# A change to a kernel

A Trainium2 kernel in Tile. Each change is traced through the code before it is run; then its result is given, and at the end why.

## The inputs

From the reference program:

~~~python
D_MODEL = 1024
BATCH = 1
SEQ = 512
DEPTH = 1
CTX_LEN = 256
GRID_W = 64
N_SUB = 3
N_MOD = 3 * N_SUB
FFN_HIDDEN = 2816
GLA_HEADS = 4
GLA_DK = 128
GLA_DV = 256
GLA_KEY = GLA_HEADS * GLA_DK
GLA_VAL = GLA_HEADS * GLA_DV
GLA_RANK = 16
GLA_TAU = 16.0
GLA_CHUNK = 64
LRU_WIDTH = 1024
LRU_BLOCKS = 8
LRU_BW = LRU_WIDTH // LRU_BLOCKS
LRU_C = 8.0
CONV_K = 4
EPS = 1e-6
IN_SIZES = (GLA_KEY, GLA_KEY, GLA_VAL, GLA_VAL, GLA_RANK, GLA_RANK,
            LRU_WIDTH, LRU_WIDTH, D_MODEL, D_MODEL)
IN_WIDTH = 2 * GLA_KEY + 2 * GLA_VAL + 2 * GLA_RANK + 2 * LRU_WIDTH + 2 * D_MODEL
kernel_name = "hybrid_gla_rglru_macaron_prefix_block"
_drawn_inputs = setup_inputs
def setup_inputs(seed: int = 0) -> dict:
    key = jax.random.key(seed)
    ks = jax.random.split(key, 32)
    nrm = jax.random.normal
    D = D_MODEL
    p = (jax.random.uniform(ks[25], (DEPTH, 2, LRU_WIDTH), minval=0.9, maxval=0.999)) ** (1.0 / LRU_C)
    return {
        "x": nrm(ks[0], (BATCH, SEQ, D)),
        "c": nrm(ks[1], (BATCH, D)),
        "ctx": nrm(ks[2], (BATCH, CTX_LEN, D)),
        "c_ctx": nrm(ks[3], (D,)),
        "w_ada": nrm(ks[4], (DEPTH, D, N_MOD * D)) * (0.5 * D ** -0.5),
        "b_ada": nrm(ks[5], (DEPTH, N_MOD * D)) * 0.02,
        "norm_w": 1.0 + 0.05 * nrm(ks[6], (DEPTH, N_SUB, D)),
        "ffn1_wi": nrm(ks[7], (DEPTH, D, 2 * FFN_HIDDEN)) * D ** -0.5,
        "ffn1_wo": nrm(ks[8], (DEPTH, FFN_HIDDEN, D)) * FFN_HIDDEN ** -0.5,
        "ffn2_wi": nrm(ks[9], (DEPTH, D, 2 * FFN_HIDDEN)) * D ** -0.5,
        "ffn2_wo": nrm(ks[10], (DEPTH, FFN_HIDDEN, D)) * FFN_HIDDEN ** -0.5,
        "w_in": nrm(ks[11], (DEPTH, D, IN_WIDTH)) * D ** -0.5,
        "gla_fup": nrm(ks[12], (DEPTH, 2, GLA_RANK, GLA_KEY)) * GLA_RANK ** -0.5,
        "gla_fb": nrm(ks[13], (DEPTH, 2, GLA_KEY)) * 0.1,
        "gla_norm_w": 1.0 + 0.05 * nrm(ks[14], (DEPTH, GLA_DV)),
        "conv_w": nrm(ks[15], (DEPTH, CONV_K, LRU_WIDTH)) * CONV_K ** -0.5,
        "conv_b": nrm(ks[16], (DEPTH, LRU_WIDTH)) * 0.02,
        "lru_wr": nrm(ks[17], (DEPTH, 2, LRU_BLOCKS, LRU_BW, LRU_BW)) * LRU_BW ** -0.5,
        "lru_br": nrm(ks[18], (DEPTH, 2, LRU_WIDTH)) * 0.02,
        "lru_wi": nrm(ks[19], (DEPTH, 2, LRU_BLOCKS, LRU_BW, LRU_BW)) * LRU_BW ** -0.5,
        "lru_bi": nrm(ks[20], (DEPTH, 2, LRU_WIDTH)) * 0.02,
        "lru_lam": jnp.log(p) - jnp.log1p(-p),
        "w_out_gla": nrm(ks[21], (DEPTH, GLA_VAL, D)) * GLA_VAL ** -0.5,
        "w_out_lru": nrm(ks[22], (DEPTH, LRU_WIDTH, D)) * LRU_WIDTH ** -0.5,
        "w_o": nrm(ks[23], (DEPTH, D, D)) * D ** -0.5,
        "final_norm_w": 1.0 + 0.05 * nrm(ks[24], (D,)),
    }
def setup_inputs(seed=0):
    import zlib
    import numpy as np
    out = dict(_drawn_inputs(seed))
    spreads = {}
    factors = {'gla_fup': 3.137,
     'gla_fb': 8.0,
     'gla_norm_w': 8.0,
     'lru_br': 64.0,
     'lru_bi': 37.34,
     'conv_b': 3.064}
    for name, (base, spread) in spreads.items():
        noise = np.random.default_rng([zlib.crc32(name.encode()), seed]).standard_normal(out[name].shape)
        drawn = base * np.exp(spread * noise) if base else spread * noise
        out[name] = __import__('jax').numpy.asarray(drawn.astype(out[name].dtype))
    for name, factor in factors.items():
        out[name] = (out[name] * factor).astype(out[name].dtype)
    return out
~~~

## The kernel

This version passes the check below. Parts that the changes do not touch are left out, as marked.

~~~python
from contextlib import ExitStack, contextmanager
from itertools import chain, cycle
import concourse.bass as bass
import concourse.tile as tile
from concourse import mybir
from concourse.masks import make_identity
from concourse._compat import with_exitstack
F32 = mybir.dt.float32
F32R = mybir.dt.float32r
I32 = mybir.dt.int32
AF = mybir.ActivationFunctionType
ALU = mybir.AluOpType
# ... lines 13 to 15 left out
P = 128
D = 1024
KT = D // P
SEQ = 512
CTX = 256
TOK = SEQ + CTX
# ... lines 22 to 26 left out
CH = 64
TAU = 16.0
EPS = 1e-6
O_Q, O_K, O_V, O_G, O_FD, O_XL, O_YL, O_GA, O_GB = 0, 512, 1024, 2048, 3072, 3104, 4128, 5152, 6176
class Block:
# ... lines 32 to 36 left out
        self.banks = ctx.enter_context(ExitStack())
# ... lines 38 to 41 left out
    def n(self, s):
        self.uid += 1
        return f"{s}_{self.uid}"
    def psum(self, pairs):
        self.banks.close()
        self.pairs = pairs
        pool = lambda n: self.banks.enter_context(self.tc.tile_pool(name=self.n("ps"), bufs=n, space=PSUM, reuse_waits="tile"))
# ... lines 49 to 54 left out
        return self.pss.tile([P, 512], F32, tag="sm", name=self.n("sm"))
    def split(self, hi, lo, src, eng=None):
        nc = self.nc
        if eng == "v":
            nc.vector.tensor_copy(hi, src)
        else:
            nc.scalar.copy(hi, src)
        rest = lambda: (nc.gpsimd if eng == "p" else nc.vector).tensor_tensor(out=lo, in0=src, in1=hi.bitcast(F32), op=ALU.subtract)
        if self.rests is None:
            rest()
        else:
            self.rests.append(rest)
    def rest(self, n=1):
        for _ in range(n):
            self.rests.pop(0)()
    @contextmanager
    def in_order(self):
# ... lines 72 to 78 stand in the diff
                if e in last:
                    self.tc.add_manual_dep(i, last[e], mybir.DependencyInfo(mybir.DependencyClass.NoSync, mybir.DependencyReason.DATA),
                                           reason="in_order")
                last[e] = i.name
    def load_raw(self, parts, kts):
        out = []
        for k in range(0, kts, 4):
            n = min(4, kts - k)
            pool, bufs = next(self.raw_pools)
            raw = pool.tile([P, 4, 256], F32, tag="raw", name=self.n("raw"), bufs=bufs)
            at = 0
            for w, r0, c0, w_cols in parts:
                src = w[r0 + k * P : r0 + (k + n) * P, c0 : c0 + w_cols].rearrange("(kt p) n -> p kt n", p=P)
                self.nc.sync.dma_start(out=raw[:, :n, at : at + w_cols], in_=src)
                at += w_cols
            out.append(raw)
        return out
    def ring(self):
        pool, bufs = next(self.piece_pools)
        t = lambda k: pool.tile([P, 512], F32R, tag="w" + k, name=self.n("w" + k), bufs=bufs)
        return t("h"), t("l")
    def load_w(self, parts, kts=KT, room=None):
        raw = self.load_raw(parts, kts)
        width = sum(p[3] for p in parts)
        out = []
        for k in range(0, kts, 2):
            h, l = (t.rearrange("p (k n) -> p k n", k=2) for t in (room or self.ring)())
            self.split(h[:, :, :width], l[:, :, :width], raw[k // 4][:, k % 4 : k % 4 + 2, :width])
            out.append((h, l))
        return out
    def stream(self, items):
        self.items = list(items)
        self.nitem = 0
        self.pending, self.live, self.rings = [], [], []
        self.held = 0
# ... lines 114 to 119 stand in the diff
        self.piece_pools, self.raw_pools = (cycle([(r[0], r[k]) for r in self.rings for _ in range(r[k])]) for k in (1, 2))
    def fetch(self, more=0):
        if self.budget is not None:
            self.budget += more
        while self.nitem < len(self.items) and self.budget != 0:
            n, make = self.items[self.nitem]
            if n == 0:
                if not self.held:
                    return
                self.held -= 1
            elif n > self.room:
                return
            self.nitem += 1
            if self.budget is not None:
                self.budget -= 1
            self.room -= n
            self.pending.append((n, make()))
    def next_w(self):
        self.fetch()
        n, w = self.pending.pop(0)
        self.live.append(n)
        return w
    def done_w(self):
        self.room += self.live.pop(0)
# ... lines 144 to 153 stand in the diff
            h, l = (t.rearrange("p (k n) -> p k n", k=2) for t in self.ring())
            self.split(h, l, raw[:, i % 2 * 2 : i % 2 * 2 + 2, :])
            return h, l
        return [(1, lambda i=i: make(i)) for i in range(4)], load
    def tile_item(self, parts, kts=KT):
        return ((kts + 1) // 2, lambda: self.load_w(parts, kts))
    def kept_item(self, parts):
        def room():
            return tuple(self.kept.tile([P, 512], F32R, tag="k" + k, name=self.n("k" + k), bufs=8) for k in "hl")
        return (0, lambda: self.load_w(parts, room=room))
    def hold(self):
        self.held += 1
        self.fetch()
    def gemm(self, jobs, segs, kts=KT, order=None, shared=False):
        nc = self.nc
        for kt in order or range(kts):
            for n, (ps, w, c0, cols) in enumerate(jobs):
                for i in range(3):
                    wk = w[kt // 2][i // 2][:, kt % 2, c0 : c0 + cols]
                    for s0, width, x in segs:
                        xs = x(kt)[(0, 1, 0)[i]]
# ... lines 175 to 180 left out
                        if shared and kt == 0 and i == 0:
                            if n:
                                self.after(ins, first)
                            first = ins
# ... lines 185 to 188 left out
            t = self.sp.tile([P, 4, P], F32, tag="ws", name=self.n("ws"), bufs=self.sums)
# ... lines 190 to 203 left out
    def half_operands(self, u):
        o = lambda k, t: lambda kt: u(k, t, kt)
        v = lambda j: lambda kt: self.T[j][kt]
        self.hx = [o(0, 0), o(1, 0), v(2), o(1, 1), v(1), v(3), v(0)]
    def half_sums(self, kt, x0, x1, last=None):
        nc, T = self.nc, self.T
        V = nc.vector
        def less(out, x, b, y):
            if b is None:
                V.tensor_tensor(out=out, in0=x, in1=y, op=ALU.subtract)
            else:
                V.scalar_tensor_tensor(out=out, in0=x, scalar=b, in1=y, op0=ALU.add, op1=ALU.subtract)
        (a, ab), (c, cb) = x1
        less(a, a, ab, x0[0])
        less(c, c, cb, a)
        less(x0[0], c, None, x0[0])
        self.split(*T[2][kt], x0[0])
        self.split(*T[1][kt], c)
        (last or V).tensor_tensor(out=c, in0=x0[1], in1=c, op=ALU.subtract)
        return a, c
    def half_gemm(self, N, out, fill):
        nc = self.nc
        banks = []
# ... lines 227 to 263 left out
    def both(self):
        return [self.useg(0), self.useg(1)]
# ... lines 266 to 270 left out
    def columns(self, g, parts):
# ... lines 272 to 274 left out
        rows = g.tile([n, P], F32, name=f"rows_{name}")
        cols = self.const.tile([P, n], F32, name=f"cols_{name}")
        at, out = 0, {}
# ... lines 278 to 281 left out
        def turn():
            ps = self.small()
            nc.tensor.transpose(ps[:, :n], rows, self.ident[:n, :n])
            nc.vector.tensor_copy(cols, ps[:, :n])
        return out, turn
    def setup(self):
# ... lines 288 to 292 left out
        v, turn = self.columns(self.tmp, (
# ... lines 294 to 315 left out
    def setup_rest(self):
        a = self.a
        v, turn = self.columns(self.tmp, (
# ... lines 319 to 336 left out
    def lru_scales(self):
        nc, c = self.nc, self.const
        V = nc.vector
# ... lines 340 to 345 left out
        V.tensor_scalar(out=g, in0=self.lam, scalar1=-1.0, scalar2=None, op0=ALU.mult)
        V.tensor_tensor(out=y, in0=self.lam, in1=g, op=ALU.max)
        V.tensor_scalar(out=y, in0=y, scalar1=100.0, scalar2=None, op0=ALU.min)
# ... lines 349 to 356 left out
        N = 9
        V.tensor_scalar(out=f, in0=y, scalar1=(-1.0) ** N / math.factorial(N), scalar2=None, op0=ALU.mult)
        for j in range(N - 1, 0, -1):
            V.scalar_tensor_tensor(out=f, in0=f, scalar=(-1.0) ** j / math.factorial(j), in1=y, op0=ALU.add, op1=ALU.mult)
        V.scalar_tensor_tensor(out=e, in0=f, scalar=1.0, in1=e, op0=ALU.add, op1=ALU.mult)
        V.tensor_scalar(out=m, in0=e, scalar1=2.0, scalar2=None, op0=ALU.add)
        V.reciprocal(out=m, in_=m)
        V.tensor_tensor(out=m, in0=m, in1=e, op=ALU.mult)
        V.tensor_tensor(out=y, in0=m, in1=m, op=ALU.mult)
        V.tensor_scalar(out=f, in0=y, scalar1=1.0 / 19, scalar2=None, op0=ALU.mult)
        for j in range(17, 2, -2):
            V.scalar_tensor_tensor(out=f, in0=f, scalar=1.0 / j, in1=y, op0=ALU.add, op1=ALU.mult)
        V.scalar_tensor_tensor(out=f, in0=f, scalar=1.0, in1=m, op0=ALU.add, op1=ALU.mult)
        V.tensor_scalar(out=g, in0=g, scalar1=0.0, scalar2=None, op0=ALU.max)
        V.scalar_tensor_tensor(out=g, in0=f, scalar=2.0, in1=g, op0=ALU.mult, op1=ALU.add)
        V.tensor_scalar(out=self.s1, in0=g, scalar1=-8.0, scalar2=None, op0=ALU.mult)
        V.tensor_scalar(out=self.s2, in0=g, scalar1=-16.0, scalar2=None, op0=ALU.mult)
        V.tensor_scalar(out=self.s1n, in0=g, scalar1=8.0, scalar2=None, op0=ALU.mult)
    def ada_parts(self, raw, k):
        t = [self.ap.tile([P, 4, 256], F32R, tag="aw" + j, name=self.n("aw" + j), bufs=3) for j in "hl"]
        self.split(*t, raw[:, 4 * k : 4 * k + 4, :])
        return t
    def ada_first(self, w):
# ... lines 380 to 383 left out
        for kt in range(KT):
            if whole:
                nc.tensor.matmul(ps[:2, :256], self.cs[:, kt, :], w[:, kt, :], start=kt == 0, stop=kt == KT - 1)
            else:
                for i in range(2):
                    nc.tensor.matmul(ps[:4, :256], self.cs4[:, kt, :], w[kt // 4][i][:, kt % 4, :],
                                     start=kt == 0 and i == 0, stop=kt == KT - 1 and i == 1)
# ... lines 391 to 397 stand in the diff
        nc = self.nc
        ps = self.small()
        for j in range(2):
            dst, r = ps[:, 2 * j : 2 * j + 2], rows[:, j * P : (j + 1) * P]
            if rows.shape[0] == 2:
# ... lines 403 to 412 left out
    def ada_load(self, chunk, t, k, bufs=2):
        raw = self.tmp.tile([P, 2, 256], F32, tag="apiece", name=self.n("apiece"), bufs=bufs)
        c0 = chunk * D + t * 256
        self.nc.sync.dma_start(out=raw, in_=self.a["w_ada"][0][k * 256 : (k + 1) * 256, c0 : c0 + 256].rearrange("(kt p) n -> p kt n", p=P))
        return raw
    def ada_mul(self, raw, acc, ns, k):
        nc = self.nc
        for kt in range(2):
# ... lines 421 to 428 left out
    def ada_raw(self, c, t):
        raw = self.ap.tile([P, KT, 256], F32, tag="araw", name=self.n("araw"), bufs=3)
# ... lines 431 to 433 left out
    def ada_gate(self):
        nc, g = self.nc, self.tmp
        raws, parts, cols = [], [], None
        for n in range(18):
            if 0 < n < 17:
# ... lines 439 to 448 left out
                if k == 3:
                    rows = g.tile([4, 256], F32, tag="arow", name=self.n("arow"), bufs=1)
# ... lines 451 to 478 left out
        row = g.tile([4, SEQ], F32, tag="ar", name=self.n("ar"), bufs=1)[:1, :w]
# ... lines 480 to 492 left out
    def ada_rest(self, jobs, extra=None, bufs=2):
# ... lines 494 to 496 left out
        rows = g.tile([32, P], F32, tag="rows", name=self.n("rows"), bufs=1)[:n]
        pieces = [(c, t, k) for c, t in jobs for k in range(4)]
        raws, todo = [], []
# ... lines 500 to 517 left out
        turn = self.setup_rest() if extra else None
# ... lines 519 to 528 left out
        for _ in range(5 if late else 2):
# ... lines 530 to 548 left out
    def sq_acc(self, kt, s, t0=0, w=None):
# ... lines 550 to 572 left out
        self.turn = ins
    def after(self, ins, first):
        self.tc.add_manual_dep(ins.ins, first.ins.name,
# ... lines 576 to 589 left out
        for kt in range(KT):
# ... lines 591 to 595 left out
    def modulate_tile(self, i, s, kt, t0, w, R, x=None):
# ... lines 597 to 603 left out
        if kt in ((2, 5, 7) if i == 2 else ()) and x is None:
# ... lines 605 to 610 left out
        self.high = nc.scalar.activation(hi, t, AF.Identity, bias=b)
        self.mark = nc.vector.scalar_tensor_tensor(out=lo, in0=t, scalar=b, in1=hi.bitcast(F32), op0=ALU.add, op1=ALU.subtract)
        return b
    def begin(self, left, side, token_pool, sums_pool, sums):
        nc, a, g = self.nc, self.a, self.tmp
        V = nc.vector
        self.setup()
        xin = []
        def load(xp, t):
            xin.append(xp.tile([P, D], F32, name=f"xin{t}"))
            nc.sync.dma_start(out=xin[t], in_=a[("x", "ctx")[t // 4]][0][t % 4 * P : (t % 4 + 1) * P, :])
        raw, part, rows, cols = {}, {}, {}, {}
        ss, m, r = (g.tile([P, 8], F32, name="s" + k) for k in "smr")
        R = g.tile([P, TOK], F32, name="R0")
        xs = self.xs = {}
        def get(*k):
            raw[k] = self.ada_raw(*k)
        def halves(*k):
            part.setdefault(k, []).append(self.ada_parts(raw[k], len(part.get(k, ()))))
        def mapped(*k):
            rows[k] = self.ada_first(part.get(k, raw[k]))
        def taken(*k):
            rows[k] = self.ada_rows(rows[k])
        def turned(*k):
            cols[k] = self.ada_turn(rows[k])
        def added(*k):
            self.ada_bias(*k, cols[k])
        def square(out, t, c, sl=slice(0, D)):
            nc.scalar.activation(out, xin[t][:, sl], AF.Square, accum_out=ss[:, c : c + 1])
        turns = {}
        def turn(t, k):
            ps = turns[t, k] = self.small()
            for kt in range(4):
                nc.tensor.transpose(ps[:, kt * P : (kt + 1) * P], xin[t][:, (4 * k + kt) * P : (4 * k + kt + 1) * P], self.ident)
        def keep(t, k):
            dst = (self.h_l, self.h_c)[t // 4][:, 4 * k : 4 * k + 4, t % 4 * P : (t % 4 + 1) * P]
            v = turns[t, k].rearrange("p (k n) -> p k n", n=P)
            if t % 2:
                nc.scalar.copy(dst, v)
            else:
                V.tensor_copy(dst, v)
        def power(t0, n):
            s = slice(t0, t0 + n)
            V.tensor_scalar(out=m[:, s], in0=ss[:, s], scalar1=1.0 / D, scalar2=EPS, op0=ALU.mult, op1=ALU.add)
            nc.scalar.activation(r[:, s], m[:, s], AF.Ln)
            nc.scalar.activation(r[:, s], r[:, s], AF.Exp, scale=-0.5)
        def factors(t0, n, pool):
            s = slice(t0, t0 + n)
            V.tensor_tensor(out=m[:, s], in0=m[:, s], in1=r[:, s], op=ALU.mult)
            V.tensor_tensor(out=m[:, s], in0=m[:, s], in1=r[:, s], op=ALU.mult)
            V.scalar_tensor_tensor(out=r[:, s], in0=m[:, s], scalar=3.0, in1=r[:, s], op0=ALU.subtract, op1=ALU.mult)
            out = []
            for t in range(n):
                out.append(pool.tile([P, P], F32, tag="dg", name=self.n("dg"), bufs=n))
                V.tensor_scalar(out=out[t], in0=self.ident, scalar1=r[:, t0 + t : t0 + t + 1], scalar2=None, op0=ALU.mult)
            return out
        def spread(t0, dgs):
            ps = self.small()
            n = len(dgs)
            for t, dg in enumerate(dgs):
                nc.tensor.matmul(ps[:, t * P : (t + 1) * P], self.ones, dg, start=True, stop=True)
            nc.scalar.copy(R[:, t0 * P : (t0 + n) * P], ps[:, : n * P])
        at = slice(0, SEQ), slice(SEQ, TOK)
        bias = lambda s, kt: self.mod[:, 0, s, kt : kt + 1]
        def normed(s, kt):
            if kt not in xs:
                xs[kt] = self.act.tile([P, TOK], F32, tag="a" + "hl"[kt // 4], name=self.n("x"), bufs=4)
            h = (self.h_l, self.h_c)[s][:, kt, :]
            V.scalar_tensor_tensor(out=xs[kt][:, at[s]], in0=h, scalar=self.amul[:, 0, s, kt : kt + 1], in1=R[:, at[s]], op0=ALU.mult, op1=ALU.mult)
        def high(s, kt):
            nc.scalar.activation(self.u_hi[:, kt, at[s]], xs[kt][:, at[s]], AF.Identity, bias=bias(s, kt))
        def low(s, kt):
            V.scalar_tensor_tensor(out=self.u_lo[:, kt, at[s]], in0=xs[kt][:, at[s]], scalar=bias(s, kt),
                                   in1=self.u_hi[:, kt, at[s]].bitcast(F32), op0=ALU.add, op1=ALU.subtract)
# ... lines 685 to 691 stand in the diff
                    b = self.small()
                    banks[n, s] = [b[:, j * CTX : (j + 1) * CTX] for j in range(2)]
                else:
                    banks[n, s] = [self.small() for _ in range(2)]
# ... lines 696 to 704 stand in the diff
        xp = xl_pool.enter_context(side("xin"))
        sq = xp.tile([P, D], F32, name="sq")
        get(1, 0)
        get(0, 0)
# ... lines 709 to 730 stand in the diff
            turn(1, 0)
            turned(1, 0)
            turn(2, 0)
            turn(3, 0)
            turned(0, 0)
            dgs = factors(0, 4, xp)
            keep(1, 0)
            self.fetch(1)
            keep(3, 0)
            keep(0, 0)
            keep(2, 0)
# ... lines 742 to 752 stand in the diff
            low(0, 0)
            self.rest()
            low(0, 1)
# ... lines 756 to 909 stand in the diff
        items, held = [], []
        for k0, k1 in self.parts[i]:
            for m in range(k0, k1, 2):
                cs = m * P, HID + m * P
# ... lines 914 to 916 left out
                elif i == 0:
                    (g, lg), (u, lu) = (self.piece_items((wi, 0, c, 256)) for c in cs)
                    self.early = lg, lu
                    items += [x for p in zip(g, u) for x in p]
                else:
                    items += [self.tile_item([(wi, 0, c, 256)]) for c in cs]
            held = [self.tile_item([(wo, k0 * P, c, 256)], k1 - k0) for _ in range(2 if k1 == HM else 1) for c in range(0, D, 256)]
        return items + held
    def ffn(self, i, first, tail, fillers, after, between, tail_pool):
        nc = self.nc
        ctx = i == 0
        W = TOK if ctx else SEQ
        N = W // 2
        bufs = max(k1 - k0 for k0, k1 in self.parts[i])
        fill = lambda: next(fillers, None)
        acts, held = [], []
        def silu():
            return self.tmp.tile([P, W], F32, tag="s", name=self.n("s"), bufs=2 if ctx else 3)
        def keep(s):
            acts.append([self.act.tile([P, W], F32R, tag="a" + k, name=self.n("a" + k), bufs=bufs) for k in "hl"])
            self.split(*acts[-1], s)
        def evac_gate(pg):
            s = silu()
            for k, g in zip((0, SEQ), pg):
                w = min(SEQ, W - k)
                self.last_silu = nc.scalar.activation(s[:, k : k + w], g[:, :w], AF.Silu)
            return s
        def evac_up(s, pu):
            for k, u in zip((0, SEQ), pu):
                w = min(SEQ, W - k)
                c = s[:, k : k + w]
                nc.vector.tensor_tensor(out=c, in0=c, in1=u[:, :w], op=ALU.mult)
            keep(s)
        def half_pair(m):
            ss = [silu(), silu()]
# ... lines 952 to 967 left out
        def down(acts, group, each, then=None):
            nk = len(acts)
            segs = []
            for s, t0, w in group:
                sl = slice(s * SEQ + t0, s * SEQ + t0 + w)
                segs.append((sl.start, w, lambda kt, sl=sl: (acts[kt][0][:, sl], acts[kt][1][:, sl])))
            for t in range(4):
                w_ = self.next_w()
                os = [self.wide(W) for _ in range(2)]
# ... lines 977 to 989 left out
                    fill()
                self.done_w()
                if t == 0 and then and not ctx:
                    then()
# ... lines 994 to 1003 stand in the diff
                held.append(lambda acts=tuple(acts): down(acts, [(0, 0, SEQ)] + ([(1, 0, CTX)] if ctx else []), lambda *k: None))
                acts.clear()
        for _ in fillers:
            pass
        self.log_exp(self.last_silu)
        tail_pool()
        then = None
        for group in tail:
            down(acts, [group], after, then)
            then = lambda group=group: between(*group)
# ... lines 1014 to 1026 stand in the diff
        def products(n, segs, order=None):
            if n not in ws:
                ws[n] = self.next_w()
            self.gemm([(out[n][j], ws[n], j * P, P) for j in range(2)], segs, order=order)
        products(0, [self.useg(0, 0, N)])
        R = self.ssq[0, N]
        self.rstd_bcast(R, N, D, R)
        xs, cs = {}, []
        def sums(kt):
            a, c = self.half_sums(kt, [self.x0[kt], self.x0[kt + 4]], [xs[kt], xs[kt + 4]])
            self.split(*self.T[0][kt], a)
            cs.append(c)
        for kt in self.paired:
            x = self.tmp.tile([P, N], F32, tag="x", name=self.n("x"), bufs=8)
            xs[kt] = x, self.modulate_tile(2, 0, kt, N, N, R, x)
        for kt in range(2):
            sums(kt)
        products(1, [self.useg(0, 0, N)])
        for n in range(2):
            products(n, [self.useg(0, N, N)], self.paired)
            self.done_w()
            if n == 0:
                for kt in range(2, 4):
                    sums(kt)
        self.T[3] = [[self.x0p.tile([P, N], F32R, tag="x0", name=self.n("T3"), bufs=KT) for _ in range(2)] for _ in range(4)]
        for kt in range(4):
# ... lines 1053 to 1059 stand in the diff
        th = tmp.tile([96, 2, 512], F32R, tag="fut", name="fut", bufs=1)
        self.fu = self.gx.tile([P, 2, 512], F32R, name="fu")
        with self.tc.issue_after(self.means.ins):
            nc.vector.memset(raw, 0.0)
        for rep in range(4):
            for d in range(2):
                nc.gpsimd.dma_start(out=raw[rep * 32 + d * 16 : rep * 32 + d * 16 + 16, d, :], in_=self.a["gla_fup"][0, d])
        nc.vector.tensor_copy(self.fu, raw)
        nc.vector.tensor_copy(th[64:96], raw[64:96])
        nc.vector.tensor_tensor(out=self.fu[64:96], in0=raw[64:96], in1=th[64:96].bitcast(F32), op=ALU.subtract)
    def fd_weights(self):
        nc = self.nc
        raw = self.load_raw([(self.a["w_in"][0], 0, O_FD, 32)], KT)
        out = []
        for k in range(0, KT, 2):
            h = self.ring()[0].rearrange("p (k n) -> p k n", k=2)
            r = raw[k // 4][:, k % 4 : k % 4 + 2, :32]
            nc.scalar.copy(h[:, :, :96].rearrange("p k (r n) -> p k r n", n=32), r[:, :, None, :].to_broadcast([P, 2, 3, 32]))
            nc.vector.tensor_tensor(out=h[:, :, 96:P], in0=r, in1=h[:, :, :32].bitcast(F32), op=ALU.subtract)
            out.append(h)
        return out
    def fd_products(self, ps, w, seg):
        _, width, x = seg
        for kt in range(KT):
# ... lines 1084 to 1131 left out
        at = 0
# ... lines 1133 to 1152 left out
    def gla_g(self, ps=None):
        nc, g = self.nc, self.tmp
        gs = self.tmpb.tile([P, 2, SEQ], F32, tag="gs", name=self.n("gs"), bufs=1)
# ... lines 1156 to 1170 left out
    def gla_inner(self, dec, v):
# ... lines 1172 to 1182 left out
        for d in range(2):
            qm, km, _ = dec[d]
# ... lines 1185 to 1212 left out
    def gla_outer(self, hd, dec, v, gs, pm, states, meanwhile=iter(())):
# ... lines 1214 to 1223 left out
        sq, s1 = self.tt([SEQ]), self.tt([SEQ])
# ... lines 1225 to 1336 left out
        for _ in fillers:
# ... lines 1338 to 1340 left out
        raw = g.tile([P, 4, P], F32, tag="gwr", name=self.n("gwr"), bufs=1)
# ... lines 1342 to 1352 left out
        rows = SEQ // CH
# ... lines 1354 to 1429 left out
    def lru(self, after):
        nc = self.nc
        self.gate_w = self.lru_gate_w(0)
        xs = self.lru_in(0)
        for t in range(4):
# ... lines 1435 to 1444 left out
            if t < 3:
                xs = self.lru_in(t + 1)
# ... lines 1447 to 1500 left out
        for _ in fillers:
            pass
        return out
    def out_proj(self, mg):
# ... lines 1505 to 1507 left out
        ws = []
        for t0 in (0, SEQ // 2):
# ... lines 1510 to 1512 left out
            for t in range(4):
# ... lines 1514 to 1530 left out
                if t0 and t == 0:
                    self.x0 = [self.x0p.tile([P, w], F32, tag="x0", name=self.n("x0"), bufs=KT) for _ in range(KT)]
# ... lines 1533 to 1581 left out
    def all_items(self):
# ... lines 1583 to 1595 left out
        for t in range(4):
# ... lines 1597 to 1601 left out
            it.append(item([(w_in, 0, O_YL + t * 256, 256)]))
        it.append(item([(w_in, 0, O_GB + 512, 256)]))
        for t in range(4):
            it.append(item([(a["w_out_lru"][0], 0, t * 256, 256)]))
            if t == 0:
                it.append(item([(w_in, 0, O_GB + 768, 256)]))
        for t in range(4):
            it.append((item if t < 2 else self.kept_item)([(a["w_o"][0], 0, t * 256, 256)]))
        it += self.ffn_items(2, a["ffn2_wi"][0], a["ffn2_wo"][0])
        return it
    def run(self, ctx, dump=None):
# ... lines 1613 to 1615 left out
        right = ctx.enter_context(ExitStack())
        rpool = lambda name: right.enter_context(tc.tile_pool(name=name, bufs=1, reuse_waits="tile", side="right"))
        side = lambda name: tc.tile_pool(name=name, bufs=1, reuse_waits="tile", side="right")
        self.ssq = {}
        self.turn = self.tmpb = None
        self.tw, self.tb = SEQ, 2
        self.h_l = self.pers.tile([P, KT, SEQ], F32, name="h_l")
        self.hg = self.const.tile([P, 2, KT], F32, name="hg")
        ada = lambda c, t, n: [(c + k // 4, k % 4) for k in range(t, t + n)]
# ... lines 1625 to 1631 stand in the diff
            def token_pool():
                up = rpool("u1")
# ... lines 1634 to 1646 stand in the diff
                def tail_pool():
                    st.close()
                    right.close()
                    up, self.ucp = rpool("ul"), ExitStack()
                    self.grow(rpool("ring2"), 2, 1)
                    cp = self.ucp.enter_context(tc.tile_pool(name="uc", bufs=1, reuse_waits="tile", side="right"))
                    self.ul_hi, self.ul_lo = (up.tile([P, KT, SEQ], F32R, name="ul_" + k) for k in ("hi", "lo"))
                    self.uc_hi, self.uc_lo = (cp.tile([P, KT, CTX], F32R, name="uc_" + k) for k in ("hi", "lo"))
# ... lines 1655 to 1666 stand in the diff
        with pool("mix") as self.mix:
            self.zg = [self.mix.tile([P, SEQ], F32, tag="g", name=f"zg{k}", bufs=KT) for k in range(KT)]
            with pool("glax") as self.gx:
                with pool("fuw") as fuw:
                    self.gate_weights(fuw)
                with ExitStack() as st:
                    with side("glab") as self.tmpb:
                        with pool("gla") as self.tmp:
                            last = self.gla()
                        self.tmp = st.enter_context(pool("yg"))
                        self.y_first(last)
# ... lines 1678 to 1681 left out
            with pool("zlp") as zp:
                self.zl = [zp.tile([P, SEQ], F32, tag="z", name=f"zl{k}", bufs=KT) for k in range(KT)]
                self.zp = zp
                self.sb, sg = [], ExitStack()
                def after():
                    self.ucp.close()
                    self.sg = sg.enter_context(side("sg"))
# ... lines 1689 to 1699 left out
        with pool("act2") as self.act, pool("ffn2") as self.tmp:
            N = SEQ // 2
            self.T = [[[self.tmp.tile([P, N], F32R, name=f"T{k}{kt}{j}") for j in "hl"] for kt in range(4)] for k in range(3)] + [None]
# ... lines 1703 to 1713 left out
def kernel(**inputs):
# ... lines 1715 to 1721 left out
    for name in _INS:
        a = _np.ascontiguousarray(inputs[name])
        arrays[f"in_{name}_dram"] = a
        args.append(nc.dram_tensor(f"in_{name}_dram", a.shape, _mybir.dt.from_np(a.dtype), kind="ExternalInput").ap())
    for i, (shape, dtype) in enumerate(_OUTS):
        dt = _mybir.dt.from_np(_np.dtype(dtype))
        args.append(nc.dram_tensor(f"out_{i}_dram", shape, dt, kind="ExternalOutput").ap())
# ... lines 1729 to 1733 left out
~~~

## The check

Each version is built for the chip and then run in the instruction-level simulator with its race detector on. The run must end, and the outputs must be finite and agree with the reference within bounds. A version can fail by a data race, a semaphore race, a deadlock, NaN or inf, wrong values, a read of memory that it has not written, or a refusal by the build. The simulator fills memory that was never written with NaN and refuses most reads of bytes that still belong to an earlier tile. Tile gives a tile its slot at its first write; tiles of one tag take their slots in the order in which the code first writes them, while other ready work may be reordered; a deadlock over slots is found when the kernel is built. The race detector takes semaphore waits and drains, with what follows from them, as order. Queue order serves between TensorE's matmuls and transposes, except in the row-tile case below; on another engine it does not order a compute instruction's write after an earlier compute instruction's read, whatever the distance. It also counts as data races, when nothing orders them, two engines on one PSUM bank and 32-partition quadrant, reads included; two matmuls from different row tiles of one tiling mode into one bank and quadrant; and two Pool instructions in which different Q7 cores both read or both write the same 16 partitions, the cores being counted from each operand's start partition. A wait on an engine's compute instruction covers its earlier compute instructions. Most reads of SBUF or PSUM bytes last written under another tensor's name are refused, padding included.

## Change 1, to the kernel above

~~~diff
--- before.py
+++ after.py
@@ -72,7 +72,7 @@
         traced = self.nc.cur_bb.bb.instructions
         n = len(traced)
         yield
-        last = {}
+        last = self.lasts
         for i in traced[n:]:
             e = i.engine
             if e in ORDERED:
@@ -114,6 +114,7 @@
         self.room = 0
         self.budget = 0
         self.rests = None
+        self.lasts = {}
     def grow(self, pool, slots, raws):
         self.rings.append((pool, slots, raws))
         self.room += slots
@@ -144,10 +145,14 @@
         self.fetch()
     def piece_items(self, part):
         raws = {}
+        w, r0, c0, w_cols = part
         def load(k):
             if k not in raws:
-                w, r0, c0, w_cols = part
-                raws[k] = self.load_raw([(w, r0 + 4 * k * P, c0, w_cols)], 4)[0]
+                pool, bufs = next(self.raw_pools)
+                raws[k] = pool.tile([P, 4, 256], F32, tag="raw", name=self.n("raw"), bufs=bufs)
+                for i in range(2):
+                    r = r0 + (4 * i + 2 * k) * P
+                    self.nc.sync.dma_start(out=raws[k][:, 2 * i : 2 * i + 2, :w_cols], in_=w[r : r + 2 * P, c0 : c0 + w_cols].rearrange("(kt p) n -> p kt n", p=P))
             return raws[k]
         def make(i):
             raw = load(i // 2)
@@ -391,7 +396,7 @@
         return ps[:n, :256]
     def ada_rows(self, ps):
         n = ps.shape[0]
-        rows = self.tmp.tile([4, 256], F32, tag="arow", name=self.n("arow"), bufs=3)
+        rows = self.tmp.tile([4, 256], F32, tag="arow", name=self.n("arow"), bufs=2)
         self.nc.scalar.copy(rows[:n], ps)
         return rows[:n]
     def ada_turn(self, rows):
@@ -685,7 +690,7 @@
         def biased(s, kt):
             x = xs[kt][:, at[s]]
             nc.scalar.activation(x, x, AF.Identity, bias=bias(s, kt))
-        banks, w = {}, ([], [])
+        banks, w = {}, ({}, {})
         def bank(n, s):
             if (n, s) not in banks:
                 if s:
@@ -696,9 +701,14 @@
             return banks[n, s]
         def products(n, s, *kts):
             for kt in kts:
-                if len(w[n]) <= kt // 2:
-                    w[n].append(self.next_w())
+                if kt // 2 not in w[n]:
+                    w[n][kt // 2] = self.next_w()
                 self.gemm([(bank(n, s)[j], w[n], j * P, P) for j in range(2)], [(0, *self.useg(s)[1:])], order=[kt], shared=s == 1)
+        def done(n):
+            for _ in range(n):
+                self.done_w()
+        araw = ExitStack()
+        self.ap = araw.enter_context(left("araw"))
         xs_pool = ExitStack()
         cp = xs_pool.enter_context(left("xctx"))
         xl_pool = ExitStack()
@@ -709,22 +719,19 @@
         for t in range(4):
             load(xp, t)
         self.early[0](0)
-        get(1, 1)
+        get(1, 2)
         self.early[1](0)
-        get(0, 1)
-        for t in range(4, 6):
-            load(cp, t)
         self.rests = []
         with self.in_order():
             mapped(1, 0)
-            square(sq, 0, 0)
+            for t in range(4):
+                square(sq, t, t)
+            get(0, 2)
+            for t in range(4, 6):
+                load(cp, t)
             taken(1, 0)
-            square(sq, 1, 1)
-            square(sq, 2, 2)
-            get(1, 2)
             mapped(0, 0)
-            get(0, 2)
-            square(sq, 3, 3)
+            get(1, 1)
             power(0, 4)
             taken(0, 0)
             turn(0, 0)
@@ -742,11 +749,12 @@
             spread(0, dgs)
             added(1, 0)
             added(0, 0)
-            mapped(1, 1)
             for t in range(4):
                 turn(t, 1)
+            mapped(1, 2)
             xl_pool.close()
             token_pool()
+            keep(1, 1)
             for kt in range(2):
                 normed(0, kt)
                 high(0, kt)
@@ -756,154 +764,159 @@
             self.fetch(1)
             self.rest()
             products(0, 0, 0, 1)
-            get(1, 3)
-            taken(1, 1)
-            keep(1, 1)
+            get(0, 1)
+            keep(3, 1)
+            halves(0, 2)
+            halves(0, 2)
+            taken(1, 2)
             keep(0, 1)
-            halves(0, 1)
-            keep(3, 1)
-            self.rest()
             keep(2, 1)
+            self.rest(2)
             products(1, 0, 0)
-            turned(1, 1)
-            added(1, 1)
-            halves(0, 1)
-            self.rest()
+            turned(1, 2)
+            added(1, 2)
             products(1, 0, 1)
             self.fetch(2)
-            mapped(0, 1)
-            get(0, 3)
             self.early[0](1)
+            get(1, 3)
             self.rest(2)
-            bank(0, 1)
-            bank(1, 1)
+            mapped(0, 2)
             junk = self.small()
             for t in range(4, 6):
                 for k in range(2):
                     square(junk, t, t + 2 * k, slice(k * 512, (k + 1) * 512))
             V.tensor_tensor(out=ss[:, 4:6], in0=ss[:, 4:6], in1=ss[:, 6:8], op=ALU.add)
             power(4, 2)
-            halves(1, 2)
+            dgs = factors(4, 2, cp)
+            halves(1, 1)
+            halves(1, 1)
+            taken(0, 2)
+            self.rest(2)
+            for t in range(4, 6):
+                for k in range(2):
+                    turn(t, k)
+                if t == 4:
+                    turned(0, 2)
+                    added(0, 2)
+            for kt in range(4, 6):
+                normed(0, kt)
+            spread(4, dgs)
+            for kt in range(4, 6):
+                high(0, kt)
+            for k in range(2):
+                keep(5, k)
+            low(0, 4)
+            low(0, 5)
+            for k in range(2):
+                keep(4, k)
+            mapped(1, 1)
+            self.early[1](1)
+            get(0, 3)
+            taken(1, 1)
+            products(0, 0, 4, 5)
+            products(1, 0, 4, 5)
+            halves(0, 1)
+            halves(0, 1)
+            for k in (0, 4):
+                for kt in (k, k + 1):
+                    normed(1, kt)
+                    high(1, kt)
+                for kt in (k, k + 1):
+                    low(1, kt)
+            self.rest(2)
+            self.fetch(2)
+            self.rest(2)
+            for kt in (0, 4):
+                for s in range(2):
+                    biased(s, kt)
+            for kt in range(2):
+                for n in range(2):
+                    products(n, 1, kt)
+            done(2)
+            mapped(0, 1)
+            xs_pool.close()
+            sums_pool(0, araw)
+            rests, self.rests = self.rests, None
+            sums(0, 0)
+            self.rests = rests
+            turned(1, 1)
             taken(0, 1)
-            dgs = factors(4, 2, g)
-            turn(4, 0)
+            added(1, 1)
+            products(0, 1, 4)
+            products(1, 1, 4)
             turned(0, 1)
             added(0, 1)
             for kt in range(2, 4):
                 normed(0, kt)
                 high(0, kt)
-            keep(4, 0)
-            low(0, 2)
-            low(0, 3)
-            turn(4, 1)
-            halves(1, 2)
-            keep(4, 1)
-            self.rest(2)
-            products(0, 0, 2)
-            turn(5, 0)
-            keep(5, 0)
-            products(0, 0, 3)
-            turn(5, 1)
-            keep(5, 1)
-            products(1, 0, 2)
-            spread(4, dgs)
-            products(1, 0, 3)
-            mapped(1, 2)
-            self.early[1](1)
-            for kt in range(4):
-                normed(1, kt)
-                high(1, kt)
-            for kt in range(4):
-                low(1, kt)
-            taken(1, 2)
-            halves(0, 2)
-            halves(0, 2)
-            self.rest(2)
-            self.fetch(2)
-            products(0, 1, 0)
-            turned(1, 2)
-            added(1, 2)
-            products(1, 1, 0)
-            products(0, 1, 1)
-            products(1, 1, 1)
-            mapped(0, 2)
-            taken(0, 2)
-            self.rest(2)
-            for _ in range(2):
-                self.done_w()
-            products(0, 1, 2)
-            turned(0, 2)
-            added(0, 2)
-            for kt in range(4, 6):
-                normed(0, kt)
-                high(0, kt)
-            low(0, 4)
-            low(0, 5)
-            products(1, 1, 2)
-            products(0, 1, 3)
-            products(1, 1, 3)
-            for kt in range(4, 6):
-                normed(1, kt)
-                high(1, kt)
-            low(1, 4)
-            low(1, 5)
+                low(0, kt)
+            products(0, 1, 5)
+            products(1, 1, 5)
+            done(2)
             halves(1, 3)
             halves(1, 3)
             self.rest(2)
-            for _ in range(2):
-                self.done_w()
-            for s, kt in ((0, 0), (0, 4), (1, 0), (1, 4)):
-                biased(s, kt)
-            products(0, 0, 4, 5)
+            halves(0, 3)
+            self.rest()
+            products(0, 0, 2, 3)
+            for kt in range(2, 4):
+                normed(1, kt)
+                high(1, kt)
+            for kt in range(2, 4):
+                low(1, kt)
             mapped(1, 3)
             taken(1, 3)
             halves(0, 3)
-            halves(0, 3)
+            self.rest()
+            products(1, 0, 2, 3)
+            self.fetch(2)
             self.rest(2)
-            self.fetch(2)
-            products(1, 0, 4)
+            mapped(0, 3)
             turned(1, 3)
             added(1, 3)
-            self.rest(2)
-            products(1, 0, 5)
-            mapped(0, 3)
             taken(0, 3)
-            xs_pool.close()
-            sums_pool()
-            self.rests = None
-            sums(0)
-            products(0, 1, 4)
+            for kt in (1, 5):
+                for s in range(2):
+                    biased(s, kt)
+            sums_pool(1, araw)
+            products(0, 1, 2)
+            products(1, 1, 2)
             turned(0, 3)
             added(0, 3)
             for kt in range(6, 8):
                 normed(0, kt)
                 high(0, kt)
-            low(0, 6)
-            low(0, 7)
+                low(0, kt)
+            products(0, 1, 3)
+            products(1, 1, 3)
+            done(2)
             for kt in range(6, 8):
                 normed(1, kt)
                 high(1, kt)
-            low(1, 6)
-            low(1, 7)
-            products(1, 1, 4)
-            products(0, 1, 5)
-            products(1, 1, 5)
-            for s, kt in ((0, 1), (0, 5), (1, 1), (1, 5)):
-                biased(s, kt)
-            sums(1)
-        def last(n):
-            products(n, 0, 6, 7)
-            products(n, 1, 6, 7)
-            if n:
+            for kt in range(6, 8):
+                low(1, kt)
+            self.rests = None
+            self.fetch(2)
+            sums(1, 0)
+        def last(evac_gate, evac_up):
+            with self.in_order():
                 for kt in (2, 6, 3, 7):
                     for s in range(2):
                         biased(s, kt)
-                for kt in range(2, 4):
-                    sums(kt)
+                products(0, 0, 6, 7)
+                products(0, 1, 6, 7)
+                sums(2, 0)
+                both = lambda n: zip(bank(n, 0), bank(n, 1))
+                gs = [evac_gate(x) for x in both(0)]
+                sums(3, 0)
+                products(1, 0, 6, 7)
+                products(1, 1, 6, 7)
                 self.budget = None
-                for _ in range(4):
-                    self.done_w()
-            return [[b for b in x] for x in zip(bank(n, 0), bank(n, 1))]
+                done(2)
+                for s, x in zip(gs, both(1)):
+                    evac_up(s, x)
+                for kt in range(4):
+                    sums(kt, 1)
         return last
     parts = ([(0, 4), (4, 8), (8, 12), (12, 14), (14, 18), (18, 22)], [], [(0, 8), (8, 16), (16, 22)])
     def ffn_items(self, i, wi, wo):
@@ -994,10 +1007,7 @@
         for k0, k1 in self.parts[i]:
             for m in range(k0, k1, 2):
                 if m == 0:
-                    g, rest = first()
-                    ss = [evac_gate(x) for x in g]
-                    for s, u in zip(ss, rest()):
-                        evac_up(s, u)
+                    first(evac_gate, evac_up)
                 else:
                     half_pair(m)
             if k1 < HM:
@@ -1014,13 +1024,23 @@
         then()
     def wide(self, w):
         return [self.small() for _ in range(0, w, SEQ)]
-    def sums_both(self, kt):
+    def sums_both(self, kt, part):
         N = TOK // 2
-        x = [self.xs[kt], self.xs[kt + 4]]
-        a, c = self.half_sums(kt, [y[:, :N] for y in x], [(y[:, N:], None) for y in x])
-        self.split(*self.T[3][kt], c)
-        self.split(*self.T[0][kt], a)
-    def first_latent(self):
+        V, T = self.nc.vector, self.T
+        x, y = self.xs[kt], self.xs[kt + 4]
+        x0, x1, y0, y1 = x[:, :N], x[:, N:], y[:, :N], y[:, N:]
+        less = lambda out, p, q: V.tensor_tensor(out=out, in0=p, in1=q, op=ALU.subtract)
+        if part:
+            less(y1, y0, y1)
+            self.split(*T[3][kt], y1)
+            self.split(*T[0][kt], x1)
+        else:
+            less(x1, x1, x0)
+            less(y1, y1, x1)
+            less(x0, y1, x0)
+            self.split(*T[2][kt], x0)
+            self.split(*T[1][kt], y1)
+    def first_latent(self, evac_gate, evac_up):
         nc, N = self.nc, SEQ // 2
         out = [[self.wide(SEQ), self.wide(SEQ)] for _ in range(2)]
         ws = {}
@@ -1053,7 +1073,8 @@
             self.split(*self.T[3][kt], cs[kt])
         self.ssq = {}
         self.half_operands(lambda k, t, kt: tuple(y[:, 4 * k + kt, t * N : (t + 1) * N] for y in (self.ul_hi, self.ul_lo)))
-        return out[0], lambda: out[1]
+        for s, u in zip([evac_gate(x) for x in out[0]], out[1]):
+            evac_up(s, u)
     def gate_weights(self, tmp):
         nc = self.nc
         raw = tmp.tile([P, 2, 512], F32, tag="fur", name="fur", bufs=1)
@@ -1625,7 +1646,7 @@
         self.psum(0)
         self.stream(self.all_items())
         self.grow(ctx.enter_context(pool("ring1")), 6, 3)
-        with pool("ws") as self.sp, pool("ctxp") as cp, pool("act1") as self.act:
+        with pool("ctxp") as cp, pool("act1") as self.act:
             self.h_c = cp.tile([P, KT, CTX], F32, name="h_c")
             N = TOK // 2
             self.sums = 4
@@ -1634,13 +1655,18 @@
                 self.u_hi, self.u_lo = (up.tile([P, KT, TOK], F32R, name="u_" + k) for k in ("hi", "lo"))
                 self.ul_hi, self.ul_lo, self.uc_hi, self.uc_lo = (
                     u[:, :, c] for c in (slice(0, SEQ), slice(SEQ, TOK)) for u in (self.u_hi, self.u_lo))
-            with pool("load") as self.tmp, ExitStack() as ar:
-                self.ap = ar.enter_context(pool("araw"))
-                def sums_pool():
-                    ar.close()
-                    tp = rpool("sums1")
-                    self.T = [[[u[:, kt, N:] for u in (self.u_hi, self.u_lo)] for kt in range(4)]]
-                    self.T += [[[tp.tile([P, N], F32R, name=f"T{k}{kt}{j}") for j in "hl"] for kt in range(4)] for k in range(1, 4)]
+            with pool("load") as self.tmp:
+                self.T = [[None] * 4 for _ in range(4)]
+                def sums_pool(i, araw):
+                    if i:
+                        araw.close()
+                    tp = rpool(f"sums{i}")
+                    for kt in (2 * i, 2 * i + 1):
+                        self.T[0][kt] = [u[:, kt, N:] for u in (self.u_hi, self.u_lo)]
+                        for k in range(1, 4):
+                            self.T[k][kt] = [tp.tile([P, N], F32R, name=f"T{k}{kt}{j}") for j in "hl"]
+                    if i:
+                        self.sp = rpool("ws")
                 last = self.begin(pool, side, token_pool, sums_pool, self.sums_both)
             with ExitStack() as st:
                 self.tmp = st.enter_context(pool("ffn1"))
@@ -1655,12 +1681,9 @@
                     self.tmp = st.enter_context(pool("ffn1t"))
                     self.tw, self.tb = SEQ, 4
                 rest = chain(self.ada_gate(), self.ada_rest(ada(3, 0, 8), True), self.ada_rest(ada(5, 0, 8)))
-                def first():
-                    def rest():
-                        u = last(1)
-                        self.half_operands(lambda k, t, kt: tuple(y[:, 4 * k + kt, t * N : (t + 1) * N] for y in (self.u_hi, self.u_lo)))
-                        return u
-                    return last(0), rest
+                def first(*evac):
+                    last(*evac)
+                    self.half_operands(lambda k, t, kt: tuple(y[:, 4 * k + kt, t * N : (t + 1) * N] for y in (self.u_hi, self.u_lo)))
                 self.ffn(0, first, [(0, 0, SEQ), (1, 0, CTX)], rest, self.sq_acc,
                          lambda s, t0, w: self.gla_first() if s else self.modulate(1, 0), tail_pool)
                 dump("h1", self.h_l, self.h_c)
~~~

### Trace

1. The diff, hunk by hunk.
- `in_order`: `last = self.lasts`, so the chain per engine carries on from one block to the next; `stream` creates the dict.
- `piece_items.load`: one raw tile [P,4,256], two DMAs, rows (4i+2k)*P.
- `ada_rows`: tag `arow`, 3 slots become 2.
- `begin`: `w` becomes dicts, `done(n)` is added, `araw` opens here on the left, and the schedule goes to kt order 0,1,4,5,2,3,6,7; loads, `halves`, `turn`, `keep`, `spread` and `sums` move.
- `last` takes the two evacuation functions and runs under `in_order`; `sums(kt, 0)` and `sums(kt, 1)` are split.
- `ffn`: `first(evac_gate, evac_up)`.
- `sums_both` is rewritten; `first_latent` evacuates for itself.
- `run`: `ws` and the sums pools go on the right, in two parts.

2. Do pieces and weights agree? Raw 0 holds kt 0,1 (i=0) and 4,5 (i=1); raw 1 holds kt 2,3 and 6,7. `make(i)` takes `raw[:, i % 2 * 2 : ...]` of `load(i // 2)`, so the items arrive as kt 0/1, 4/5, 2/3, 6/7, gate and up in turn. `next_w()` is first called for `products(0,0,0,1)`, `(1,0,0)`, `(0,0,4,5)`, `(1,0,4,5)`, `(0,0,2,3)`, `(1,0,2,3)`, then 6/7. The key `kt // 2` gets 0,2,1,3, and the gemm reads `w[kt // 2]`. They agree.

3. Ring room is 6. Fetches of 1, 1, 2, 2 leave 0; `done(2)` gives 2 after both segments of kt 0,1; `done(2)` after kt 4,5 gives 4; `fetch(2)` for kt 6,7 leaves 2. Raw slots are 3: the fourth raw, `early[1](1)`, needs gate raw 0, whose deferred subtractions were popped before it. Enough slots.

4. Do `araw` (3 slots), `aw` (3) and `arow` (2) recycle early? `get(0,2)` follows `mapped(1,0)`; `get(1,1)` follows `mapped(0,0)`; `get(0,1)` follows `mapped(1,2)`; `get(1,3)` follows the `rest(2)` of `halves(0,2)`; `get(0,3)` follows that of `halves(1,1)`. The fourth `aw` pair follows `mapped(0,2)`, and the tenth follows `mapped(1,3)`. For `arow`, `taken(1,2)` follows `turned(1,0)`, and each later one follows the turn two before it. No fault in these three.

5. Modulation columns: tile t serves kt 2t and 2t+1. `normed(0,4)` comes after `added(1,2)`, and `high(0,4)` after `added(0,2)`; for kt 2,3 after (1,1) and (0,1), for 6,7 after (1,3) and (0,3). All are written before they are read.

6. PSUM at the context turns. One `small()` tile is [P,512] F32, 2 KiB, one bank of eight. By then `products(0,0,...)` and `products(1,0,...)` have written `banks[0,0]` and `banks[1,0]`, four banks held until `last`. The loop turns (4,0), (4,1), (5,0), (5,1): four more, which nothing evacuates until `keep(5, k)` and `keep(4, k)`. That makes 8 of 8. The `turned(0,2)` bank is gone after `added(0,2)`.

7. `spread(4, dgs)` then calls `self.small()` for a ninth bank and writes it by matmul. Which instruction frees one? `keep(5, k)` is `nc.scalar.copy` (t odd); `keep(4, k)` is `V.tensor_copy`. In the code the scalar stream is: the copy of `R` from spread's bank, `high(0,4)`, `high(0,5)`, `keep(5,0)`, `keep(5,1)`. The vector stream is `low(0,4)`, `low(0,5)`, `keep(4,0)`, `keep(4,1)`, and `low` reads what `high` wrote. If the scalar engine is chained by `in_order`, `keep(5)` stands after the copy of `R`, which needs the spread, which needs a bank. `keep(4)` can also go free only if the vector engine is unchained. With both chained the ring closes.

8. Which engines does `in_order` chain? The definition of `ORDERED` is in lines left out. The printed body keys `last[e]` by engine and tests `e in ORDERED`, so it is written for several engines. The block orders scalar squares, copies and vector remainders by hand, which suggests that those engines are in it. That is an inference. The next place is tested for each engine separately.

9. `last` under `in_order`. `xs[kt]` is `self.act.tile([P, TOK], ..., tag="a" + "hl"[kt // 4], bufs=4)`: kt 0 to 3 fill the four `ah` slots, kt 4 to 7 the four `al` slots, in pool `act1`. `keep` in `ffn(0)` allocates `self.act.tile(..., tag="a" + k, bufs=bufs)`, where `bufs` is the largest of 4,4,4,2,4,4 = 4. Same pool, same tags, same four slots.

10. Before the change all four sums ended inside `last(1)` and the evacuation came afterwards. Now `for s, x in zip(gs, both(1)): evac_up(s, x)` runs first, then `for kt in range(4): sums(kt, 1)`. `sums(0,1)` still reads `x1 = self.xs[0][:, N:]` and reads and writes `self.xs[4][:, N:]`. The first `keep` needs one `ah` and one `al` slot. Could another `xs` tile be free? Each of kt 0..3 has a part 1 that reads both `xs[kt]` and `xs[kt + 4]`, so all eight tiles are live until after both `evac_up` calls. No slot is free.

11. Does reordering rescue it? The first `keep` does `nc.scalar.copy(hi, src)` into `ah` and a vector subtraction into `al`. Releasing an `xs` in `ah` needs the scalar copy into `T[0][kt]` and its vector remainder. Releasing one in `al` needs `less(y1, y0, y1)` on the vector engine and the copy into `T[3]`. With the scalar engine chained, the `hi` copy precedes the `T` copies in the chain and waits on their release. With the vector engine chained, the `lo` subtraction precedes `less` and waits on it. Either one alone makes a cycle; only with both outside `ORDERED` could the sums be taken first.

12. Remaining places. `sums_both` part 0 makes x1-x0, then y1-x1, then y1-x0, the same values as the old `half_sums`; part 1 makes y0-y1, as the old last line did. `T[0]` writes `u_hi[:, kt, N:]` after all products that read it. The pools close in the order `xctx`, then `araw`. The space total cannot be formed from the printed lines. No other fault shows.

13. Weighing: two slot cycles, the ninth PSUM bank at `spread(4, dgs)` and the `ah`/`al` slots at the first `keep`. The second needs only one of the two engines chained. Both would be found when the build schedules, before any value exists. The doubt is the unseen `ORDERED`. The forecast is a deadlock over tile slots at build.

Verdict before the run: it deadlocks (chance of passing: 13 in 100).

### Result

The version deadlocked.

~~~text
DeadlockException: Deadlock detected!
Tile sm_69_416 (needed by I-417, InstMatmult from kernel.py::676) is waiting for a slot of tag 'sm' of pool 'ps_1' (bufs=8); all of that tag's slots are held by sm_36_284, sm_37_285, sm_44_313, sm_45_314, sm_62_388, sm_63_393, sm_65_402, sm_66_407.
Tile raw_111_781 (needed by I-782, InstDMACopy from kernel.py::92) is waiting for a slot of tag 'raw' of pool 'ring1' (bufs=3); all of that tag's slots are held by raw_110_779, raw_51_338, raw_71_445.
If the tiles on a line above must be live at the same time, raise bufs= for their tag or give some of them another tag.
  line 1752, in kernel: with _tile.TileContext(nc) as tc:
~~~

## Trying a fix

Step 7 found it: `sm_69_416` is spread's bank (I-417); `sm_36`, `sm_37`, `sm_44`, `sm_45` are the product banks, `sm_62`, `sm_63`, `sm_65`, `sm_66` the turns. `raw_111_781` likely waits on the stalled chain. A repair can evacuate before spreading. Steps 9 to 11's slot cycle needs mending too.

~~~diff
--- before.py
+++ after.py
@@ -801,4 +801,6 @@
             for kt in range(4, 6):
                 normed(0, kt)
+            for k in range(2):
+                keep(4, k)
             spread(4, dgs)
             for kt in range(4, 6):
@@ -808,6 +810,4 @@
             low(0, 4)
             low(0, 5)
-            for k in range(2):
-                keep(4, k)
             mapped(1, 1)
             self.early[1](1)
@@ -914,7 +914,8 @@
                 self.budget = None
                 done(2)
-                for s, x in zip(gs, both(1)):
+                for kt, (s, x) in enumerate(zip(gs, both(1))):
+                    sums(kt, 1)
                     evac_up(s, x)
-                for kt in range(4):
+                for kt in range(2, 4):
                     sums(kt, 1)
         return last
~~~

`keep(4, 0)` and `keep(4, 1)` need only their own turns, so two banks come free before the spread asks for one. Each `sums(kt, 1)` now ends the use of one `ah` and one `al` tile before the `keep` that needs them. Later bank counts reach eight but not nine. The doubts are a space total that the printed lines do not give and a further wait among left-out lines. A pass is likelier than not. Chance of passing: 77 in 100.

The patched version passed the check.

The run confirms that the two moves together let the build finish and the check pass; the patched version was not run on a chip. No run tested either hunk alone, so the `ah`/`al` cycle stays unproven. For the check the patch cures the fault. It gives up both `evac_up` calls ahead of every `sums(kt, 1)`, and `spread` ahead of `keep(4, k)`. "need only their own turns" is false: on VectorE's chain `normed(0, 4)` and `normed(0, 5)` also stand before them.

## Why change 1 failed

The rule is the slot rule of tag `sm` in the message: a further tile waits until some holder is released, and that release must not depend, through data or through an engine's chain, on an instruction that uses the waiting tile. Here `keep(5, k)` stood behind the copy of `R` on ScalarE's chain. `keep(4, k)` stood behind `low(0, 4)` on VectorE's chain, and `low(0, 4)` reads what `high(0, 4)` writes behind that same copy. The printed `in_order` body makes those chains for the engines in `ORDERED`, whose definition is not printed.

In the passing kernel each context turn had its `keep` before the next turn, and `spread(4, dgs)` followed all of them.

On a chip. The build stops while the instructions are being ordered, so no program exists and nothing reaches a chip.

The trace in hindsight. Steps 6 and 7 decided it. One clause is wrong: step 10, "the evacuation came afterwards". Before the change `evac_gate` ran between `last(0)` and `last(1)`; only `evac_up` came after. Step 8 rested on the unprinted `ORDERED`, and said so; the message fits both engines being chained, for it shows the turns of `t` 4, which VectorE evacuates, still held beside those of `t` 5, which ScalarE evacuates.

The second cycle, at `ah`/`al` in steps 9 to 11, is not named by the message and was not run by itself. The patched version does not have it: `sums(0, 1)` stands ahead of the first `evac_up` and `sums(1, 1)` ahead of the second, so each `keep` finds one slot of each tag.

To carry over. When a change reorders work inside a block that fixes each engine's order, count the live PSUM tiles of the tag at every new request, and where no slot is free, check that some holder's evacuation can finish without waiting, through data or through any engine's chain, on an instruction that uses the requested tile.
